# A change to a kernel

A Trainium2 kernel in raw Bass. Each change is traced through the code before it is run; then its result is given, and at the end why.

## The inputs

From the reference program:

~~~python
D_MODEL = 2048
BATCH = 1
SEQ = 256
DEPTH = 2
CHUNK = 64
Q_BLOCK = 128
HEAD_DIM = 128
EPS = 1e-6
A_HEADS = 6
A_DIM = A_HEADS * HEAD_DIM
B_HEADS = 6
B_Q_LORA = 512
B_KV_LORA = 256
B_NOPE = 128
B_ROPE = 64
B_V = 128
B_DIM = B_HEADS * B_V
ROPE_THETA = 10000.0
C_HEADS = 4
C_QK = 64
C_V = 2 * C_QK
C_DIM = C_HEADS * C_V
REL_BUCKETS = 32
REL_MAX_DIST = 128
D_MIX = A_DIM + B_DIM + C_DIM
IN_SIZES = (A_DIM, A_DIM, A_DIM, A_HEADS, A_DIM,
            B_Q_LORA, B_KV_LORA, B_ROPE, B_DIM,
            2 * C_HEADS * C_QK, 2 * C_HEADS * C_QK, C_DIM, C_DIM)
IN_OFFSETS = tuple(int(v) for v in np.cumsum(IN_SIZES)[:-1])
N_IN = int(sum(IN_SIZES))
DEPTH_2 = 1
HEAD_DIM_2 = 64
D_MIX_2 = D_MODEL
N_HEADS_A = (D_MIX_2 // 2) // HEAD_DIM_2
N_KV_A = N_HEADS_A // 4
WINDOW = 128
N_PREV_A = WINDOW // CHUNK
N_HEADS_B = (D_MIX_2 // 2) // HEAD_DIM_2
N_PREV_B = 8
REL_CLIP = 128
N_REL = 2 * REL_CLIP + 1
DA_Q = N_HEADS_A * HEAD_DIM_2
DA_KV = N_KV_A * HEAD_DIM_2
def setup_inputs(seed=0):
    out = dict(first_inputs(seed))
    for name, value in second_inputs(seed + 1).items():
        if name != "x":
            out[name + "_2"] = value
    return out
def setup_inputs(seed=0):
    import zlib
    import numpy as np
    out = dict(_drawn_inputs(seed))
    spreads = {}
    factors = {'norm_g': 3.295,
     'mla_q_norm_g': 8.0,
     'mla_kv_norm_g': 8.0,
     'lambda_q1': 4.225,
     'lambda_q2': 3.047,
     'lambda_k2': 3.991,
     'diff_subln_g': 7.998,
     'g_mix_2': 7.823,
     'sinks_a_2': 4.769,
     'rel_bias_b_2': 2.917,
     'g_out_a_2': 7.029,
     'g_out_b_2': 8.0,
     'g_ffn_2': 5.356,
     'b_router_group_2': 8.0,
     'b_router_expert_2': 6.731,
     'g_final_2': 8.435,
     'b_ada_final_2': 2.886}
    for name, (base, spread) in spreads.items():
        noise = np.random.default_rng([zlib.crc32(name.encode()), seed]).standard_normal(out[name].shape)
        drawn = base * np.exp(spread * noise) if base else spread * noise
        out[name] = __import__('jax').numpy.asarray(drawn.astype(out[name].dtype))
    for name, factor in factors.items():
        out[name] = (out[name] * factor).astype(out[name].dtype)
    return out
~~~

## The kernel

This version passes the check below. Parts that the changes do not touch are left out, as marked.

~~~python
from contextlib import ExitStack
import math
import numpy as np
import concourse.bass as bass
from concourse import mybir
F32 = mybir.dt.float32
F32R = mybir.dt.float32r
I32 = mybir.dt.int32
ALU = mybir.AluOpType
ACT = mybir.ActivationFunctionType
AX = mybir.AxisListType
P = 128
T = 256
TT = T // P
D = 2048
KT = D // P
# ... lines 17 to 23 left out
AHEAD = 2
ADA_PIECES = 64
REL_LEN = P + T
HALF = CHUNK_ELEMS // 2
LOWEST = -3e38
MASKED = -1e30
# ... lines 30 to 36 stand in the diff
N_PAR = _at
class Tally:
    def __init__(self):
        self.order = {}
    def add(self, sem, event, it=0):
        table = self.order.setdefault(sem, {})
        assert (event, it) not in table, (sem, event, it)
        table[event, it] = len(table) + 1
    def at(self, sem, event, it=0, each=1):
        return each * self.order[sem][event, it]
class Chain:
    def __init__(self, eng, sem, start=0, it=0, per_iteration=0):
        self.eng, self.sem, self.n = eng, sem, 0
        self.start, self.it, self.per = start, it, per_iteration
    def link(self, ins):
        self.n += 1
        ins.then_inc(self.sem, 1)
        self.eng.wait_ge(self.sem, self.it * self.per + (self.start + self.n))
# ... lines 55 to 61 left out
def over_rms(pool, chain, sums, pair, mean, half, out):
    chain.link(pool.tensor_tensor(pair, sums[:, :, 0:2], sums[:, :, 2:4], ALU.add))
    chain.link(pool.tensor_tensor(mean, pair[:, :, 0], pair[:, :, 1], ALU.add))
# ... lines 65 to 153 left out
def first_parameters(norm_g, qn_g, kvn_g, b_forget, lams, subln_g, w_in):
    par = np.zeros((P, DEPTH, N_PAR), np.float32)
    lam = np.zeros((P, DEPTH, 256), np.float32)
    def put(name, l, a):
        par[:, l, PAR[name][0]:PAR[name][1]] = a
    for l in range(DEPTH):
# ... lines 160 to 166 stand in the diff
        put("lam_init", l, lam_init)
        put("one_minus", l, 1.0 - lam_init)
        put("w_f", l, w_in[l][:, 2304:2310].reshape(KT, P, 6).transpose(1, 0, 2).reshape(P, KT * 6))
    return par, lam
def with_followers(pieces, followers, tail):
# ... lines 172 to 186 left out
def layer_schedule():
    pieces = [("tok", b, g) for b in range(4) for g in range(4)]
# ... lines 189 to 237 left out
    at = steps.index(("subnorm", 3))
# ... lines 239 to 271 left out
def psum_plan(flat, tally):
# ... lines 273 to 281 left out
    for l, s in flat:
        kind = s[0]
# ... lines 284 to 286 left out
        elif kind == "x_rows":
            take(s, 7)
        elif kind == "piece":
            what = s[2]
            if what in ("tok", "out") and s[4] == 0:
# ... lines 292 to 303 left out
                take(("low_norm", j))
        elif kind == "rope":
            take(s)
        elif kind == "score":
            take(s, 4 + n_score % 2)
# ... lines 309 to 315 stand in the diff
    return bass.AP(tensor=ap.tensor, offset=ap.offset, ap=[list(a) for a in ap.ap] + [[0, n]])
def repeated_column(column, n=P):
    return bass.AP(tensor=column.tensor, offset=column.offset, ap=[list(column.ap[0]), [0, n]])
def row_of_ones(ident, h):
    return repeated_column(ident[0:6, h:h + 1])
# ... lines 321 to 326 left out
def first_block(nc, whole, ctx, d, x, ssq_x, c0, mod):
    steps = layer_schedule()
    flat = all_steps()
    tally = Tally()
# ... lines 331 to 363 left out
    for l, s in flat:
        kind = s[0]
        if kind == "squares":
            for t in range(TT):
                tally.add("squared", (s[1], t), l)
            if s[1] == 3 and l < DEPTH:
                tally.add("rstd", "x", l)
        elif kind == "prepare":
            tally.add("forget_weights", 0, l)
        elif kind == "x_rows":
            tally.add("diag", "x", l)
        elif kind == "split_x":
            tally.add("h_head", s[1], l)
            tally.add("h_tail", s[1], l)
        elif kind == "low_stats":
            tally.add("rstd", "low", l)
# ... lines 380 to 382 left out
                tally.add("low_head", j, l)
                tally.add("low_tail", j, l)
        elif kind == "mixed":
            tally.add("m_head", s[1], l)
            tally.add("m_tail", s[1], l)
# ... lines 388 to 394 stand in the diff
            tally.add("shifted", s[1:], l)
            tally.add("exped", s[1:], l)
            if s[1] != "C" or s[3] == 1:
                tally.add("probs", s[1:3], l)
        elif kind == "subnorm":
# ... lines 400 to 405 left out
    at = tally.at
    sem = {}
    names = list(tally.order) + ["act_chain", "dve_chain", "pool_chain", "x_in", "consts", "setup_act", "setup_dve",
                                 "setup_pe", "rel_out", "rel_in", "bias"]
    for name in names:
        sem[name] = whole.enter_context(nc.semaphore(f"b1_{name}"))
    def sb(name, shape, dt=F32):
        return ctx.enter_context(nc.sbuf_tensor(f"s1_{name}", shape, dt))
# ... lines 414 to 417 left out
    h_head = sb("h_head", [P, KT, T], F32R)
    h_tail = sb("h_tail", [P, KT, T], F32R)
    mixed = sb("mixed", [P, KT, T])
    par = sb("par", [P, DEPTH, N_PAR])
    rrow = sb("rrow", [P, T])
# ... lines 423 to 425 left out
    wf_head = sb("wf_head", [P, 96], F32R)
    wf_tail = sb("wf_tail", [P, 96], F32R)
    diag = sb("diag", [P, 4, P])
    ssq_pair = sb("ssq_pair", [P, TT, 2])
    ssq = sb("ssq", [P, 8])
    rstd = sb("rstd", [P, 8])
    half = sb("half", [P, 8])
# ... lines 433 to 439 stand in the diff
    v_ab = sb("v_ab", [P, TT, 768])
    v_c = sb("v_c", [P, TT, 512])
    gate = sb("gate", [P, 3, T])
    gate_raw = sb("gate_raw", [P, T])
    nope_k = sb("nope_k", [P, 6, T])
# ... lines 445 to 452 left out
    onehot, rel_rows = s_buf[0:REL_BUCKETS, 0, :], nope_k[:, :, :].rearrange("p k c -> p (k c)")
    psum = [ctx.enter_context(nc.psum_tensor(f"b1_ps{b}", [P, 512], F32)) for b in range(8)]
    rel_dram = nc.dram_tensor("rel_rows_dram", [P, 4 * REL_LEN], F32, kind="Internal").ap()
    ident, ones, tri, eps = c0[:, 0:P], c0[:, P:2 * P], c0[:, 2 * P:3 * P], c0[:, 3 * P:3 * P + 1]
    cos, sin = c1[:, 0:T], c1[:, T:2 * T]
    fox_mask, chunk_mask = c1[:, 2 * T:3 * T], c1[:, 3 * T:4 * T]
    swap = c1[:, 4 * T:4 * T + P]
    cq_tok = mixed[:, 12:16, :].rearrange("p (t a) c -> p t (a c)", t=TT)
    ckv_tok = mixed[:, 10:12, :]
# ... lines 462 to 467 stand in the diff
    def full(eng, event, l):
        b = bank_of[event, l]
        eng.wait_ge(sem[f"full{b}"], at(f"full{b}", event, l))
        return psum[b]
    def piece_used(eng, i, l):
        if (i, l) in tally.order["used"]:
            eng.wait_ge(sem["used"], at("used", i, l))
        else:
            what = pieces[i][2]
            last = {"tok": pieces[i][2:4] + (1,), "out": pieces[i][2:4] + (1,), "feat": pieces[i][2:],
# ... lines 478 to 486 left out
    def freed(eng, event, l):
        b = bank_of[event, l]
        eng.wait_ge(sem[f"free{b}"], at(f"free{b}", event, l))
    def free_sem(event, l):
        return sem[f"free{bank_of[event, l]}"]
    def full_sem(event, l):
        return sem[f"full{bank_of[event, l]}"]
    def bank_for(pe, event, l):
        b = bank_of[event, l]
        order = list(tally.order[f"full{b}"])
        n = order.index((event, l))
        if n:
            pe.wait_ge(sem[f"free{b}"], at(f"free{b}", *order[n - 1]))
        return psum[b]
# ... lines 501 to 525 left out
    def _(sp):
# ... lines 527 to 535 left out
        def load_bias():
            sp.wait_ge(sem["rel_out"], 16)
# ... lines 538 to 553 left out
    def _(pool):
        pool.memset(half[:, :], -0.5).then_inc(sem["pool_chain"], 1)
        pool.wait_ge(sem["pool_chain"], 1)
        chain = Chain(pool, sem["pool_chain"], 1)
        for l in range(DEPTH):
# ... lines 559 to 565 left out
            pool.tensor_tensor(rstd[:, 0:2], ssq[:, 0:2], half[:, 0:2], ALU.pow).then_inc(sem["rstd"], 1)
# ... lines 567 to 574 left out
            pool.tensor_tensor(rstd[:, 2:6], ssq[:, 2:6], half[:, 2:6], ALU.pow).then_inc(sem["rstd"], 1)
# ... lines 576 to 581 left out
            ins.then_inc(sem["bias"], 1)
    @block.scalar
    def _(act):
        act.preload_act_table_set(ACT_SET)
        act.wait_ge(sem["consts"], 16 * CONST_LOADS)
        act.activation(c_col[:, 1, :], c_col[:, 0, :], ACT.Exp, scale=-1.0).then_inc(sem["setup_act"], 1)
# ... lines 588 to 591 left out
        act.dma_start(rel_dram, rel_rows).then_inc(sem["rel_out"], 16)
# ... lines 593 to 601 left out
        if True:
            chain = Chain(act, sem["act_chain"])
            split_head(0)
            for l, s in flat:
# ... lines 606 to 615 left out
                elif kind == "turn_x":
# ... lines 617 to 620 left out
                    for k in range(2):
                        f = 4 * n + k
                        ins = act.activation(mixed[:, f, :], ps[:, k * T:(k + 1) * T], ACT.Copy,
                                             scale=par_of("norm_g", l, f, f + 1))
                    ins.then_inc(free_sem(("turn_x", n, 0), l), 1)
                elif kind == "split_x":
# ... lines 627 to 629 left out
                    act.activation(h_head[:, sl, :], mixed[:, sl, :], ACT.Copy).then_inc(sem["h_head"], 1)
                elif kind == "x_rows":
                    ps = full(act, s, l)
                    act.activation(rrow[:, :], ps[:, 0:T], ACT.Copy).then_inc(free_sem(s, l), 1)
                elif kind == "piece":
# ... lines 635 to 639 left out
                    if what == "tok" and s[4] == 3:
                        b = s[3]
                        for t in range(TT):
                            ev = ("tok", b, t)
                            ps = full(act, ev, l)
                            if (b, t) == (0, 0):
                                act.wait_ge(sem["h_tail"], at("h_tail", 4, l))
# ... lines 647 to 649 left out
                            if (b, t) == (0, 0):
                                act.wait_ge(sem["squared"], at("squared", (3, 1), l))
                                act.wait_ge(sem["rstd"], at("rstd", "x", l))
# ... lines 653 to 665 left out
                            ins.then_inc(free_sem(ev, l), 1)
                    elif what == "low":
                        for u in range(4):
# ... lines 669 to 672 left out
                            for dst, src, scale in low_tiles(n):
                                where = nope_q[:, dst, :] if dst < 6 else nope_k[:, dst - 6, :] if dst < 12 \
                                    else rope[:, dst - 12, :]
                                ins = act.activation(where, ps[:, src * T:(src + 1) * T], ACT.Copy,
                                                     scale=bscale if scale else 1.0)
                            ins.then_inc(free_sem(ev, l), 1)
                    elif what == "lowv":
                        full(act, ("value", "A", 5), l)
                        for u in range(4):
                            ps = full(act, ("lowv", u), l)
                            act.activation(v_ab[:, u // 2, (u % 2) * 384:(u % 2) * 384 + 384], ps[:, 0:384],
                                           ACT.Copy).then_inc(free_sem(("lowv", u), l), 1)
                elif kind == "gate":
# ... lines 686 to 689 left out
                    freed(act, ev, l)
                    gs = gate[:, gate_slot(ev, l), :]
                    chain.link(act.activation(gs, gate_raw[:, :], ACT.Exp, scale=-1.0))
                    chain.link(act.activation(gs, gs, ACT.Ln, bias=1.0))
                    act.activation(gs, gs, ACT.Exp, scale=-1.0).then_inc(sem["sigmoid"], 1)
                elif kind == "low_norm":
                    for j in range(3):
                        ps = full(act, ("low_norm", j), l)
                        for k in range(2):
                            f = 2 * j + k
                            g = par_of("qn_g", l, f, f + 1) if f < 4 else par_of("kvn_g", l, f - 4, f - 3)
                            ins = act.activation(mixed[:, f, :], ps[:, k * T:(k + 1) * T], ACT.Copy, scale=g)
                        ins.then_inc(free_sem(("low_norm", j), l), 1)
                        freed(act, ("low_norm", j), l)
                        act.activation(low_head[:, 2 * j:2 * j + 2, :], mixed[:, 2 * j:2 * j + 2, :],
# ... lines 705 to 718 stand in the diff
                    sl = a % 2
                    act.activation(s_buf[:, sl, 0:P], s_buf[:, sl, 0:P], ACT.Exp, bias=stat[:, sl, 2:3],
                                   accum_out=stat[:, sl, 4:5])
                    act.activation(s_buf[:, sl, P:384], s_buf[:, sl, P:384], ACT.Exp, bias=stat[:, sl, 3:4],
                                   accum_out=stat[:, sl, 5:6]).then_inc(sem["exped"], 1)
                elif kind == "turn":
                    n = turn_no[s[1:]]
                    if n >= 2 or l:
                        last, l_last = before(turns, n - 2, l)
                        full(act, ("value",) + last[1:], l_last)
                    ps = full(act, s, l)
                    act.activation(p_t[:, n % 2, :], ps[:, 0:384], ACT.Copy).then_inc(free_sem(s, l), 1)
                elif kind == "subnorm":
                    ps = full(act, s, l)
                    act.activation(o_c[:, 2, :], ps[:, 0:T], ACT.Ln, bias=eps, scale=1.0 / P)\
                       .then_inc(free_sem(s, l), 1)
                    freed(act, s, l)
                    act.activation(o_c[:, 2, :], o_c[:, 2, :], ACT.Exp, scale=-0.5).then_inc(sem["orstd"], 1)
                elif kind == "mixed":
# ... lines 738 to 742 left out
                    sl = slice(*MIXED_TILES[g])
                    mixed_ready(act, sl.stop - 1, l)
                    act.activation((h_head if g else low_head)[:, sl, :], mixed[:, sl, :], ACT.Copy)\
# ... lines 746 to 748 left out
    def _(pe):
# ... lines 750 to 755 left out
        def three(out, head, tail, m_head, m_tail, first, last):
            pe.matmul(out, head, m_head, start=first, stop=False, skip_group_check=True)
            pe.matmul(out, head, m_tail, start=False, stop=False, skip_group_check=True)
            return pe.matmul(out, tail, m_head, start=False, stop=last, skip_group_check=True)
        pe.wait_ge(sem["x_in"], 16)
        if True:
            for l, s in flat:
                kind = s[0]
                if kind == "turn_x":
# ... lines 765 to 768 left out
                    for j in range(2):
# ... lines 770 to 774 left out
                        ins.then_inc(full_sem(("turn_x", n, j), l), 1)
                elif kind == "x_rows":
# ... lines 777 to 780 left out
                    ins.then_inc(full_sem(s, l), 1)
                elif kind == "piece":
# ... lines 783 to 787 left out
                    if what in ("tok", "out"):
                        n, g = s[3], s[4]
                        if what == "tok" and n == 0:
                            pe.wait_ge(sem["h_tail"], at("h_tail", (0, 2, 3, 4)[g], l))
                        if what == "out":
                            pe.wait_ge(sem["m_tail"], at("m_tail", g, l))
                        for part, t in ((0, 0), (0, 1), (1, 0), (1, 1)):
# ... lines 795 to 805 left out
                            if g == 3 and part:
                                ins.then_inc(full_sem(ev, l), 1)
                        if g < 3:
                            ins.then_inc(sem["used"], 1)
                    elif what == "feat":
# ... lines 811 to 817 left out
                        ins.then_inc(full_sem(ev, l), 1)
                    elif what == "low":
                        pe.wait_ge(sem["low_tail"], at("low_tail", 2, l))
                        for u in range(4):
# ... lines 822 to 835 left out
                            ins.then_inc(full_sem(ev, l), 1)
                    elif what == "lowv":
                        halves.second(None)
                        for u in range(4):
                            t, half_no = u // 2, u % 2
                            ev = ("lowv", u)
                            ps = bank_for(pe, ev, l)
                            for k in range(2):
                                cols = slice(k * 768 + half_no * 384, k * 768 + half_no * 384 + 384)
                                tok = slice(t * P, (t + 1) * P)
                                ins = three(ps[:, 0:384], low_head[:, 4 + k, tok], low_tail[:, 4 + k, tok],
# ... lines 847 to 849 left out
                            ins.then_inc(full_sem(ev, l), 1)
                elif kind == "low_norm":
                    pe.wait_ge(sem["diag"], at("diag", "low", l))
                    for j in range(3):
                        ev = ("low_norm", j)
                        ps = bank_for(pe, ev, l)
# ... lines 856 to 859 left out
                                    ckv_tok[:, t, (f - 4) * P:(f - 3) * P]
                                col = k * T + t * P
                                ins = pe.matmul(ps[:, col:col + P], src, diag[:, (0 if f < 4 else 2) + t, :],
                                                start=True, stop=True)
                        ins.then_inc(full_sem(ev, l), 1)
# ... lines 865 to 884 stand in the diff
                    ps = bank_for(pe, s, l)
                    pe.matmul(ps[:, 0:T], swap, rope[:, j, :], start=True, stop=True)\
                        .then_inc(full_sem(s, l), 1)
                elif kind == "score":
                    _, name, h, j = s
# ... lines 890 to 896 stand in the diff
                        pe.wait_ge(sem["roped"], at("roped", 3, l))
                        r = slice(64 * (h % 2), 64 * (h % 2) + 64)
                        pairs = [(nope_q[:, h, :], nope_k[:, h, :]), (rope[r, h // 2, :], rope[r, 3, :])]
                    else:
                        freed(pe, ("feat", "cq", h), l)
                        freed(pe, ("feat", "ck", h), l)
                        r = slice(64 * j, 64 * j + 64)
                        pairs = [(qk[r, h % 2, 0, :], qk[r, h % 2, 1, :])]
                    ps = bank_for(pe, s, l)
                    for t, out, n_keys in ((0, slice(0, P), P), (1, slice(P, 384), T)):
# ... lines 907 to 909 left out
                        if name == "A":
                            ins = pe.matmul(ps[:, out], row_of_ones(ident, h), ncum[:, 0:n_keys],
                                            start=False, stop=True)
                    ins.then_inc(full_sem(s, l), 1)
                elif kind == "turn":
                    pe.wait_ge(sem["probs"], at("probs", s[1:], l))
                    ps = bank_for(pe, s, l)
# ... lines 917 to 919 left out
                    ins.then_inc(full_sem(s, l), 1)
                elif kind == "value":
                    _, name, h = s
                    freed(pe, ("turn", name, h), l)
# ... lines 924 to 929 left out
                    pe.matmul(ps[:, P:T], v[:, 1, h * P:(h + 1) * P], p[:, T:384], start=False, stop=True,
                              skip_group_check=True).then_inc(full_sem(s, l), 1)
                elif kind == "subnorm":
                    pe.wait_ge(sem["osq"], at("osq", s[1], l))
                    ps = bank_for(pe, s, l)
                    pe.matmul(ps[:, 0:T], ones, o_c[:, 1, :], start=True, stop=True)\
                        .then_inc(full_sem(s, l), 1)
                elif kind == "ada_sum":
# ... lines 938 to 942 left out
                    ins.then_inc(full_sem(s, l), 1)
                elif kind == "ada_turn":
# ... lines 945 to 948 left out
                    ins.then_inc(full_sem(s, l), 1)
            x_done(pe, DEPTH - 1)
    @block.vector
    def _(dve):
# ... lines 953 to 956 left out
        chain = Chain(dve, sem["dve_chain"])
# ... lines 958 to 986 left out
        if True:
            split_tail(0)
            for l, s in flat:
# ... lines 990 to 996 left out
                elif kind == "turn_x":
# ... lines 998 to 1003 left out
                    ins.then_inc(free_sem(("turn_x", n, 1), l), 1)
                elif kind == "split_x":
                    j = s[1]
                    sl = slice(*SPLIT_TILES[j])
                    dve.wait_ge(sem["h_head"], at("h_head", j, l))
                    dve.tensor_tensor(h_tail[:, sl, :], mixed[:, sl, :], h_head[:, sl, :].bitcast(F32),
                                      ALU.subtract).then_inc(sem["h_tail"], 1)
                elif kind == "x_rows":
                    dve.wait_ge(sem["rstd"], at("rstd", "x", l))
# ... lines 1013 to 1015 left out
                elif kind == "piece":
# ... lines 1017 to 1021 left out
                    if what == "feat" and s[3] in ("aq", "ak", "cq", "ck", "kr"):
# ... lines 1023 to 1029 left out
                        if name[1] == "q":
                            dve.scalar_tensor_tensor(out=out, in0=ps[:, 0:T], scalar=(128 if name[0] == "a" else 64) ** -0.5, in1=rrow[:, :], op0=ALU.mult, op1=ALU.mult)\
                               .then_inc(free_sem(ev, l), 1)
                        else:
                            dve.tensor_tensor(out, ps[:, 0:T], rrow[:, :], ALU.mult).then_inc(free_sem(ev, l), 1)
                    if what == "out" and s[4] == 3:
                        n = s[3]
                        for t in range(TT):
                            ps = full(dve, ("out", n, t), l)
                            xs = x[:, t, n * 512:(n + 1) * 512]
                            dve.tensor_tensor(xs, ps[:, :], xs, ALU.add).then_inc(free_sem(("out", n, t), l), 1)
                elif kind == "gate":
# ... lines 1042 to 1048 left out
                    dve.tensor_scalar(gate_raw[:, :], gate_raw[:, :], -43.0, None, ALU.max)\
                       .then_inc(free_sem(ev, l), 1)
# ... lines 1051 to 1071 left out
                elif kind == "ada_turn":
                    ps = full(dve, s, l)
                    at_mod = slice(l * 4 + s[1], l * 4 + s[1] + 1)
                    dve.tensor_tensor(mod[:, at_mod, :].rearrange("p a (g c) -> p (a g) c", c=4),
                                      ps[:, :].rearrange("p (c g u) -> p g c u", c=4, g=4)[:, :, :, 0],
                                      ada_bias[:, at_mod, :].rearrange("p a (g c) -> p (a g) c", c=4), ALU.add)\
                       .then_inc(free_sem(s, l), 1)
                elif kind == "low_stats":
                    dve.wait_ge(sem["rstd"], at("rstd", "low", l))
                    full(dve, ("x_rows",), l)
                    for m in range(4):
                        ins = dve.tensor_scalar(diag[:, m, :], ident, rstd[:, 2 + m:3 + m], None, ALU.mult)
                    ins.then_inc(sem["diag"], 1)
                elif kind == "low_norm":
                    for j in range(3):
                        dve.wait_ge(sem["low_head"], at("low_head", j, l))
                        sl = slice(2 * j, 2 * j + 2)
                        dve.tensor_tensor(low_tail[:, sl, :], mixed[:, sl, :], low_head[:, sl, :].bitcast(F32),
# ... lines 1090 to 1108 stand in the diff
                        dve.wait_ge(sem["roped"], at("roped", j - 1, l))
                    ps = full(dve, s, l)
                    dve.tensor_tensor(o_c[:, 0, :], ps[:, 0:T], sin, ALU.mult).then_inc(free_sem(s, l), 1)
                    chain.link(dve.tensor_tensor(o_c[:, 1, :], rope[:, j, :], cos, ALU.mult))
                    dve.tensor_tensor(rope[:, j, :], o_c[:, 0, :], o_c[:, 1, :], ALU.add)\
                       .then_inc(sem["roped"], 1)
                elif kind == "score":
# ... lines 1116 to 1121 left out
                    bias = {"A": fox_mask, "B": chunk_mask, "C": c_bias[:, h % 4, :]}[name]
                    if s[1:] == ("C", 0, 0):
                        dve.wait_ge(sem["bias"], 1)
                    ps = full(dve, s, l)
                    dve.memset(carrier[:, 0:1], 0.0)
                    dve.tensor_tensor_reduce(out=s_buf[:, sl, 0:P], in0=ps[:, 0:P], in1=bias[:, P:T], scale=1.0,
                                             scalar=LOWEST, op0=ALU.add, op1=ALU.max,
                                             accum_out=stat[:, sl, 0:1])
                    dve.tensor_tensor_reduce(out=s_buf[:, sl, P:384], in0=ps[:, P:384], in1=bias, scale=1.0,
                                             scalar=LOWEST, op0=ALU.add, op1=ALU.max,
                                             accum_out=stat[:, sl, 1:2]).then_inc(free_sem(s, l), 1)
                    freed(dve, s, l)
# ... lines 1134 to 1154 left out
                elif kind == "value":
                    _, name, h = s
                    ps = full(dve, s, l)
                    if name == "C":
# ... lines 1159 to 1162 left out
                        dve.tensor_copy(o_c[:, 0, :], ps[:, 0:T]).then_inc(free_sem(s, l), 1)
# ... lines 1164 to 1166 left out
                    else:
                        ev = ("feat", name.lower() + "g", h)
                        dve.wait_ge(sem["gate"], at("gate", ev, l))
                        dve.tensor_tensor(mixed[:, h + (6 if name == "B" else 0), :], ps[:, 0:T],
                                          gate[:, gate_slot(ev, l), :], ALU.mult).then_inc(free_sem(s, l), 1)
# ... lines 1172 to 1180 left out
                elif kind == "mixed":
# ... lines 1182 to 1185 left out
                    dve.tensor_tensor(tail[:, sl, :], mixed[:, sl, :], head[:, sl, :].bitcast(F32),
                                      ALU.subtract).then_inc(sem["m_tail"], 1)
# ... lines 1188 to 1217 left out
    at = steps.index(("onorm", "B"))
# ... lines 1219 to 1221 left out
def second_attention(nc, whole, ctx, d, x, ssq_x, c0, mod, mod_dram, turned):
    steps = second_schedule()
    tally = Tally()
# ... lines 1225 to 1237 left out
        kind = s[0]
# ... lines 1239 to 1276 left out
        kind = s[0]
# ... lines 1278 to 1292 left out
    at = tally.at
    sem = {name: whole.enter_context(nc.semaphore(f"b2_{name}"))
           for name in list(tally.order) + ["dve_chain", "pool_chain", "consts", "first_normed", "rel_in"]}
    sem["mod_rows"] = turned
    def sb(name, shape, dt=F32):
        return ctx.enter_context(nc.sbuf_tensor(f"s2_{name}", shape, dt))
# ... lines 1299 to 1301 left out
    h_head = sb("h_head", [P, KT, T], F32R)
    h_tail = sb("h_tail", [P, KT, T], F32R)
# ... lines 1304 to 1309 left out
    rstd = sb("rstd", [P, 4])
# ... lines 1311 to 1327 left out
    ident, ones, eps = c0[:, 0:P], c0[:, P:2 * P], c0[:, 3 * P:3 * P + 1]
    band, chunk_mask = c2[:, 0:T], c2[:, T:2 * T]
    g_mix, sinks, out_gain = par[:, 0:16], par[:, 16:32], par[:, 32:48]
    shift, scale = mod[:, 0, :], mod[:, 1, :]
    x_tiles = x[:, :, :].rearrange("p t (k f) -> p t k f", k=KT)
    def full(eng, event):
        b = bank_of[event]
        eng.wait_ge(sem[f"full{b}"], at(f"full{b}", event))
        return psum[b]
    def freed(eng, event):
        b = bank_of[event]
        eng.wait_ge(sem[f"free{b}"], at(f"free{b}", event))
    def free_sem(event):
        return sem[f"free{bank_of[event]}"]
    def full_sem(event):
        return sem[f"full{bank_of[event]}"]
    def bank_for(pe, event):
        b = bank_of[event]
        order = list(tally.order[f"full{b}"])
        n = order.index((event, 0))
        if n:
            pe.wait_ge(sem[f"free{b}"], at(f"free{b}", order[n - 1][0]))
        return psum[b]
# ... lines 1351 to 1385 left out
    def _(pool):
        pool.memset(half[:, :], -0.5).then_inc(sem["pool_chain"], 1)
        chain = Chain(pool, sem["pool_chain"], 1)
        over_rms(pool, chain, ssq_x, ssq_pair[:, :, :], ssq[:, 2:4], half[:, 2:4], rstd[:, 2:4])\
            .then_inc(sem["rstd"], 1)
        pool.wait_ge(sem["squared"], at("squared", 0))
        chain.link(pool.tensor_scalar(ssq[:, 0:2], ssq[:, 0:2], 1.0 / D, EPS, ALU.mult, ALU.add))
        pool.tensor_tensor(rstd[:, 0:2], ssq[:, 0:2], half[:, 0:2], ALU.pow).then_inc(sem["rstd"], 1)
# ... lines 1394 to 1397 left out
        ins.then_inc(sem["bias"], 1)
    @block.scalar
    def _(act):
        act.preload_act_table_set(ACT_SET)
        act.wait_ge(sem["mod_rows"], 2)
        act.activation(mod_t[:, :], psum[7][:, 0:P], ACT.Copy).then_inc(sem["mod_rows"], 1)
# ... lines 1404 to 1410 left out
        for s in steps:
            kind = s[0]
            if kind == "norm":
# ... lines 1414 to 1420 left out
                for j in range(8):
                    if j % 2 == 0:
                        ps = full(act, ("norm", j))
                        for k in range(2):
                            f = 2 * j + k
                            ins = act.activation(mixed[:, f, :], ps[:, k * T:(k + 1) * T], ACT.Identity,
                                                 scale=gain[:, f:f + 1], bias=shift[:, f:f + 1])
                        ins.then_inc(free_sem(("norm", j)), 1)
                    freed(act, ("norm", j))
                    act.activation(h_head[:, 2 * j:2 * j + 2, :], mixed[:, 2 * j:2 * j + 2, :], ACT.Copy)\
                       .then_inc(sem["h_head"], 1)
            elif kind == "piece":
# ... lines 1433 to 1436 left out
                if s[2:] == ("va", 1):
                    for t in range(TT):
                        ps = full(act, ("va", t))
                        act.activation(v[:, t, 0:256], ps[:, 0:256], ACT.Copy).then_inc(free_sem(("va", t)), 1)
                elif what == "tok" and s[4] == 3:
                    for t in range(TT):
# ... lines 1443 to 1445 left out
                        act.activation(v[:, t, lo:lo + 512], ps[:, :], ACT.Copy).then_inc(free_sem(ev), 1)
                elif what == "feat":
# ... lines 1448 to 1454 left out
                    act.activation(dst[:, t % 2, :], ps[:, 0:T], ACT.Copy,
                                   scale=0.125 if name[0] == "q" else 1.0).then_inc(free_sem(ev), 1)
            elif kind == "score":
# ... lines 1458 to 1460 left out
                if name == "A":
# ... lines 1462 to 1466 left out
                    act.activation(slope_bias[:, sl, :], band, ACT.Copy, scale=-slope).then_inc(sem["slope"], 1)
# ... lines 1468 to 1470 left out
                if name == "A":
                    act.activation(stat[:, sl, 0:2], stat[:, sl, 2:4], ACT.Exp,
                                   bias=sinks[:, 2 * t + j:2 * t + j + 1])
                act.activation(s_buf[:, sl, P:384], s_buf[:, sl, P:384], ACT.Exp, bias=stat[:, sl, 3:4],
                               accum_out=stat[:, sl, 5:6]).then_inc(sem["exped"], 1)
            elif kind == "turn":
# ... lines 1477 to 1480 left out
                act.activation(p_t[:, n % 4, :], ps[:, 0:384], ACT.Copy).then_inc(free_sem(s), 1)
            elif kind == "value":
                _, name, t = s
                ps = full(act, s)
                act.activation(mixed[:, t + (8 if name == "B" else 0), :], ps[:, 0:T], ACT.Copy)\
                   .then_inc(free_sem(s), 1)
            elif kind == "onorm":
# ... lines 1488 to 1495 left out
                act.activation(o_rstd[:, :], ps[:, 0:T], ACT.Ln, bias=eps, scale=1.0 / 1024)\
                   .then_inc(free_sem(s), 1)
                freed(act, s)
                act.activation(o_rstd[:, :], o_rstd[:, :], ACT.Exp, scale=-0.5).then_inc(sem["orstd"], 1)
# ... lines 1500 to 1515 left out
    def _(pe):
        def three(out, head, tail, m_head, m_tail, first, last):
            pe.matmul(out, head, m_head, start=first, stop=False, skip_group_check=True)
            pe.matmul(out, head, m_tail, start=False, stop=False, skip_group_check=True)
            return pe.matmul(out, tail, m_head, start=False, stop=last, skip_group_check=True)
        pe.transpose(psum[7][:, 0:P], mod[:, :, :].rearrange("p a k -> p (a k)"), ident).then_inc(sem["mod_rows"], 1)
        for s in steps:
            kind = s[0]
            if kind == "norm":
                pe.wait_ge(sem["diag"], 1)
                for j in range(8):
# ... lines 1527 to 1532 left out
                    ins.then_inc(full_sem(("norm", j)), 1)
            elif kind == "piece":
# ... lines 1535 to 1538 left out
                if i == 0:
                    pe.wait_ge(sem["h_tail"], at("h_tail", 7))
                if what == "feat":
# ... lines 1542 to 1548 left out
                    ins.then_inc(full_sem(ev), 1)
                else:
# ... lines 1551 to 1556 left out
                    for part, t in ((0, 0), (0, 1), (1, 0), (1, 1)):
                        ev = ("va", t) if what == "va" else (what, s[3], t)
                        ps = bank_for(pe, ev) if g == 0 and part == 0 else psum[bank_of[ev]]
                        tok = slice(t * P, (t + 1) * P)
# ... lines 1561 to 1567 left out
                        if g == last and part:
                            ins.then_inc(full_sem(ev), 1)
                    if g < last:
                        ins.then_inc(sem["used"], 1)
            elif kind == "score":
# ... lines 1573 to 1585 left out
                pe.matmul(ps[:, P:384], q[:, P:T], k[:, :], start=True, stop=True).then_inc(full_sem(s), 1)
            elif kind == "turn":
# ... lines 1588 to 1592 left out
                ins.then_inc(full_sem(s), 1)
            elif kind == "value":
# ... lines 1595 to 1609 left out
                ins.then_inc(full_sem(s), 1)
            elif kind == "onorm":
# ... lines 1612 to 1615 left out
                ins.then_inc(full_sem(s), 1)
    @block.vector
    def _(dve):
        chain = Chain(dve, sem["dve_chain"])
# ... lines 1620 to 1627 left out
        for s in steps:
            kind = s[0]
            if kind == "norm":
                dve.wait_ge(sem["gate_row"], 16)
                dve.wait_ge(sem["rstd"], at("rstd", "first"))
# ... lines 1633 to 1640 left out
                dve.wait_ge(sem["rstd"], at("rstd", 0))
# ... lines 1642 to 1645 left out
                for j in range(1, 8, 2):
# ... lines 1647 to 1651 left out
                    ins.then_inc(free_sem(("norm", j)), 1)
                    freed(dve, ("norm", j))
                    for m in (j - 1, j):
                        dve.wait_ge(sem["h_head"], at("h_head", m))
                        sl = slice(2 * m, 2 * m + 2)
                        dve.tensor_tensor(h_tail[:, sl, :], mixed[:, sl, :], h_head[:, sl, :].bitcast(F32),
                                          ALU.subtract).then_inc(sem["h_tail"], 1)
            elif kind == "piece":
# ... lines 1660 to 1663 left out
                if what == "out" and s[4] == 3:
                    n = s[3]
                    dve.wait_ge(sem["gate_row"], 32)
                    for t in range(TT):
# ... lines 1668 to 1671 left out
                        dve.tensor_tensor(gated[:, t, :], ps[:, :], gate_row[:, cols], ALU.mult)\
                           .then_inc(free_sem(("out", n, t)), 1)
# ... lines 1674 to 1676 left out
            elif kind == "score":
# ... lines 1678 to 1682 left out
                if name == "A":
                    dve.wait_ge(sem["slope"], a + 1)
                    bias = slope_bias[:, sl, :]
                else:
                    if (t, j) == (0, 0):
                        dve.wait_ge(sem["bias"], 1)
                    bias = rel[:, 2 * t + j, :]
# ... lines 1690 to 1692 left out
                dve.tensor_tensor_reduce(out=s_buf[:, sl, P:384], in0=ps[:, P:384], in1=bias, scale=1.0,
                                         scalar=LOWEST, op0=ALU.add, op1=ALU.max,
                                         accum_out=stat[:, sl, 1:2]).then_inc(free_sem(s), 1)
# ... lines 1696 to 1720 left out
            elif kind == "mixed":
# ... lines 1722 to 1724 left out
                dve.tensor_tensor(h_tail[:, sl, :], mixed[:, sl, :], h_head[:, sl, :].bitcast(F32),
                                  ALU.subtract).then_inc(sem["m_tail"], 1)
# ... lines 1727 to 1738 left out
def experts(nc, whole, ctx, d, x, ssq_x, c0, mod, mod_dram, out):
# ... lines 1740 to 1743 left out
    sem = {n: whole.enter_context(nc.semaphore(f"b3_{n}")) for n in sem_names}
    arrived = [whole.enter_context(nc.semaphore(f"b3_arrived{c}")) for c in range(PIECES_E)]
    def sb(name, shape, dt=F32):
        return ctx.enter_context(nc.sbuf_tensor(f"s3_{name}", shape, dt))
# ... lines 1748 to 1762 left out
    rstd = sb("rstd", [P, 4])
# ... lines 1764 to 1780 left out
    ident, ones = c0[:, 0:P], c0[:, P:2 * P]
# ... lines 1782 to 1786 left out
    shift, scale = mod[:, 3, :], mod[:, 4, :]
# ... lines 1788 to 1840 left out
    def _(pool):
# ... lines 1842 to 1844 left out
        chain = Chain(pool, sem["pool_chain"], 3)
        over_rms(pool, chain, ssq_x, ssq_pair[:, :, :], ssq[:, 0:2], half[:, 0:2], rstd[:, 0:2])\
            .then_inc(sem["rstd"], 1)
        pool.wait_ge(sem["squared"], 1)
        over_rms(pool, chain, ssq_x, ssq_pair[:, :, :], ssq[:, 2:4], half[:, 2:4], rstd[:, 2:4])\
            .then_inc(sem["rstd"], 1)
    @block.scalar
    def _(act):
        act.preload_act_table_set(ACT_SET)
        act.wait_ge(sem["affine"], 1)
        for j in range(0, 8, 2):
            act.wait_ge(sem["normed"], j + 1)
            for k in range(2):
                f = 2 * j + k
                ins = act.activation(h_t[:, f, :], psum[:, j % 4, k * T:(k + 1) * T], ACT.Identity,
                                     scale=gain[:, f:f + 1], bias=shift[:, f:f + 1])
            ins.then_inc(sem["read_a"], 1)
        def x_heads(k):
            for t in range(TT):
                ins = act.activation(x_head[:, k % X_SPLITS, t, :], x_tiles[:, t, k, :], ACT.Copy,
                                     scale=rstd[:, t:t + 1])
# ... lines 1866 to 1869 left out
        act.wait_ge(sem["rstd"], 1)
# ... lines 1871 to 1876 left out
        for k in range(X_SPLITS, KT + 2):
# ... lines 1878 to 1880 left out
            for m in gathers_read(k, 0):
                act.wait_ge(sem["gathered"], m + 1)
                act.activation(picked[:, m, 0:PICKED], psum[:, m % 4, :], ACT.Identity,
                               scale=gain[:, m:m + 1], bias=shift[:, m:m + 1]).then_inc(sem["read_a"], 1)
# ... lines 1885 to 2020 left out
    def _(dve):
        chain = Chain(dve, sem["dve_chain"])
        link = chain.link
# ... lines 2024 to 2027 left out
        dve.wait_ge(sem["rstd"], 1)
# ... lines 2029 to 2067 left out
        link(dve.scalar_tensor_tensor(out=el, in0=r3(6), scalar=MASKED, in1=el, op0=ALU.mult, op1=ALU.add))
# ... lines 2069 to 2189 left out
        dve.wait_ge(sem["rstd"], 2)
# ... lines 2191 to 2267 left out
def build(nc, d, out):
    with ExitStack() as ctx:
        x = ctx.enter_context(nc.sbuf_tensor("x_tokens", [P, TT, D], F32))
        ssq_x = ctx.enter_context(nc.sbuf_tensor("ssq_x", [P, TT, 4], F32))
        c0 = ctx.enter_context(nc.sbuf_tensor("c0_sb", [P, 3 * P + 1], F32))
        mod = ctx.enter_context(nc.sbuf_tensor("mod", [P, 8, KT], F32))
# ... lines 2274 to 2280 left out
~~~

## The check

Each version is built for the chip and then run in the instruction-level simulator with its race detector on. The run must end, and the outputs must be finite and agree with the reference within bounds. A version can fail by a data race, a semaphore race, a deadlock, NaN or inf, wrong values, a read of memory that it has not written, or a refusal by the build. The simulator fills memory that was never written with NaN and refuses most reads of bytes that still belong to an earlier tile.

## Change 1, to the kernel above

~~~diff
--- before.py
+++ after.py
@@ -30,7 +30,7 @@
 ACT_SET = "natural_log_exp_and_others"
 PAR = {}
 _at = 0
-for _name, _n in (("norm_g", 16), ("qn_g", 4), ("kvn_g", 2), ("b_forget", 6),
+for _name, _n in (("norm_g", 16), ("qn_g", 4), ("kvn_g", 2), ("b_forget", 1),
                   ("subln_g", 1), ("lam_init", 1), ("one_minus", 1), ("w_f", 96)):
     PAR[_name] = (_at, _at + _n)
     _at += _n
@@ -160,7 +160,7 @@
         put("norm_g", l, norm_g[l].reshape(KT, P).T)
         put("qn_g", l, qn_g[l].reshape(4, P).T)
         put("kvn_g", l, kvn_g[l].reshape(2, P).T)
-        put("b_forget", l, b_forget[l][None, :])
+        put("b_forget", l, np.pad(b_forget[l], (0, P - 6))[:, None])
         lam[:, l, :] = np.concatenate([v[l] for v in lams])[None, :]
         put("subln_g", l, subln_g[l][:, None])
         lam_init = 0.8 - 0.6 * math.exp(-0.3 * l)
@@ -309,7 +309,7 @@
             n_score += 1
         elif kind in ("turn", "subnorm", "ada_sum", "ada_turn"):
             take(s, 6)
-        elif kind in ("value", "forget", "cumsum"):
+        elif kind in ("value", "forget"):
             take(s, 7)
     return where
 def repeated(ap, n):
@@ -388,7 +388,8 @@
         elif kind == "forget":
             tally.add("f_abs", 0, l)
             tally.add("f_ln", 0, l)
-            tally.add("logf", 0, l)
+        elif kind == "cumsum":
+            tally.add("decay", 0, l)
         elif kind == "rope":
             tally.add("roped", s[1], l)
         elif kind == "score":
@@ -433,7 +434,6 @@
     carrier = sb("carrier", [P, 3])
     low_head = sb("low_head", [P, 6, T], F32R)
     low_tail = sb("low_tail", [P, 6, T], F32R)
-    fbuf = sb("fbuf", [P, 5, 12])
     ncum = sb("ncum", [6, T])
     lams = sb("lam", [P, DEPTH, 8])
     qk = sb("qk", [P, 2, 2, T])
@@ -462,6 +462,8 @@
     nope_q = mixed[:, 6:12, :]
     rope = mixed[:, 12:16, :]
     x_tiles = x[:, :, :].rearrange("p t (k f) -> p t k f", k=KT)
+    def f_row(n):
+        return nope_k[0:6, n, :]
     def par_of(name, l, lo=0, hi=None):
         a, b = PAR[name]
         return par[:, l, a + lo:(b if hi is None else a + hi)]
@@ -705,14 +707,11 @@
                                        ACT.Copy).then_inc(sem["low_head"], 1)
                 elif kind == "forget":
                     act.wait_ge(sem["f_abs"], at("f_abs", 0, l))
-                    chain.link(act.activation(fbuf[:, 3, :], fbuf[:, 2, :], ACT.Exp, scale=-1.0))
-                    act.activation(fbuf[:, 4, :], fbuf[:, 3, :], ACT.Ln, bias=1.0).then_inc(sem["f_ln"], 1)
+                    chain.link(act.activation(f_row(3), f_row(2), ACT.Exp, scale=-1.0))
+                    act.activation(f_row(4), f_row(3), ACT.Ln, bias=1.0).then_inc(sem["f_ln"], 1)
                 elif kind == "ada_sum":
                     ps = full(act, s, l)
                     act.activation(ada_acc[:, 0:512], ps[:, :], ACT.Copy).then_inc(free_sem(s, l), 1)
-                elif kind == "cumsum":
-                    ps = full(act, s, l)
-                    act.activation(ncum[:, :], ps[0:6, 0:T], ACT.Copy, scale=-1.0).then_inc(free_sem(s, l), 1)
                 elif kind == "score":
                     a = score_no[s[1:]]
                     act.wait_ge(sem["shifted"], at("shifted", s[1:], l))
@@ -865,20 +864,10 @@
                 elif kind == "forget":
                     pe.wait_ge(sem["forget_weights"], at("forget_weights", 0, l))
                     ps = bank_for(pe, s, l)
-                    for t in range(TT):
-                        for k in range(KT):
-                            tok = slice(t * P, (t + 1) * P)
-                            ins = three(ps[:, 6 * t:6 * t + 6], h_head[:, k, tok], h_tail[:, k, tok],
-                                        wf_head[:, 6 * k:6 * k + 6], wf_tail[:, 6 * k:6 * k + 6],
-                                        k == 0, k == KT - 1)
+                    for k in range(KT):
+                        ins = three(ps[0:6, 0:T], wf_head[:, 6 * k:6 * k + 6], wf_tail[:, 6 * k:6 * k + 6],
+                                    h_head[:, k, :], h_tail[:, k, :], k == 0, k == KT - 1)
                     ins.then_inc(full_sem(s, l), 1)
-                elif kind == "cumsum":
-                    pe.wait_ge(sem["logf"], at("logf", 0, l))
-                    ps = bank_for(pe, s, l)
-                    pe.matmul(ps[0:6, 0:P], fbuf[:, 0, 0:6], tri, start=True, stop=True)
-                    pe.matmul(ps[0:6, P:T], fbuf[:, 0, 0:6], ones, start=True, stop=False)
-                    pe.matmul(ps[0:6, P:T], fbuf[:, 0, 6:12], tri, start=False, stop=True)\
-                        .then_inc(full_sem(s, l), 1)
                 elif kind == "rope":
                     j = s[1]
                     freed(pe, ("feat", "kr", 0) if j == 3 else ("low", (6 + j) // 4, (6 + j) % 4), l)
@@ -890,7 +879,7 @@
                     if name == "A":
                         freed(pe, ("feat", "aq", h), l)
                         freed(pe, ("feat", "ak", h), l)
-                        freed(pe, ("cumsum",), l)
+                        pe.wait_ge(sem["decay"], at("decay", 0, l))
                         pairs = [(qk[:, h % 2, 0, :], qk[:, h % 2, 1, :])]
                     elif name == "B":
                         freed(pe, ("low", 2, 3), l)
@@ -1090,19 +1079,20 @@
                                           ALU.subtract).then_inc(sem["low_tail"], 1)
                 elif kind == "forget":
                     ps = full(dve, s, l)
-                    for t in range(TT):
-                        ins = dve.scalar_tensor_tensor(out=fbuf[:, 1, 6 * t:6 * t + 6], in0=ps[:, 6 * t:6 * t + 6],
-                                                       scalar=rstd[:, t:t + 1], in1=par_of("b_forget", l),
-                                                       op0=ALU.mult, op1=ALU.add)
-                    ins.then_inc(free_sem(s, l), 1)
+                    freed(dve, ("x_rows",), l)
+                    dve.wait_ge(sem["rel_out"], 16)
+                    dve.tensor_tensor(f_row(0), ps[0:6, 0:T], rrow[0:6, :], ALU.mult).then_inc(free_sem(s, l), 1)
                     freed(dve, s, l)
-                    dve.tensor_scalar(fbuf[:, 0, :], fbuf[:, 1, :], 0.0, None, ALU.min)
-                    dve.scalar_tensor_tensor(out=fbuf[:, 2, :], in0=fbuf[:, 1, :], scalar=-1.0, in1=fbuf[:, 1, :],
+                    bias = par_of("b_forget", l)[0:6, :]
+                    dve.tensor_scalar(f_row(1), f_row(0), bias, 0.0, ALU.add, ALU.min)
+                    chain.link(dve.tensor_scalar(f_row(0), f_row(0), bias, None, ALU.add))
+                    dve.scalar_tensor_tensor(out=f_row(2), in0=f_row(0), scalar=-1.0, in1=f_row(0),
                                              op0=ALU.mult, op1=ALU.max).then_inc(sem["f_abs"], 1)
+                elif kind == "cumsum":
                     dve.wait_ge(sem["f_ln"], at("f_ln", 0, l))
                     dve.wait_ge(sem["f_abs"], at("f_abs", 0, l))
-                    dve.tensor_tensor(fbuf[:, 0, :], fbuf[:, 0, :], fbuf[:, 4, :], ALU.subtract)\
-                       .then_inc(sem["logf"], 1)
+                    dve.tensor_tensor_scan(out=ncum[:, :], data0=f_row(4), data1=f_row(1), initial=0.0,
+                                           op0=ALU.add, op1=ALU.subtract).then_inc(sem["decay"], 1)
                 elif kind == "rope":
                     j = s[1]
                     if j:
~~~

### Trace

1. The hunks in order.
- Parameter table: `b_forget` shrinks from 6 columns to 1, so later offsets and `N_PAR` fall by 5.
- `first_parameters`: the bias goes down partitions 0..5 of one column.
- `psum_plan`: `cumsum` no longer takes bank 7.
- Tally: `logf` is replaced by `decay`, added at `cumsum`.
- `fbuf` is removed, and `f_row(n)` is `nope_k[0:6, n, :]`.
- ScalarE: Exp and Ln run on rows 3 and 4; the `cumsum` copy to `ncum` is dropped.
- TensorE: `forget` writes `ps[0:6, 0:T]`; the `cumsum` matmuls are dropped.
- TensorE score A waits on `decay` in place of free of `cumsum`.
- VectorE: rewritten `forget`, and a scan in `cumsum` that writes `ncum`.

2. Does the new column get the right values? `put` writes `par[:, l, a:a+1]`, shape (128, 1), from `np.pad(b_forget[l], (0, P - 6))[:, None]`, which is 6 + 122 = 128 rows by 1. The shapes agree. The reader takes `par_of("b_forget", l)[0:6, :]`, shape [6, 1], with head h on partition h. `w_f` and the others are fetched by name from `PAR`, so the shift by 5 carries over.

3. Is the `forget` matmul the same product, transposed? `three(out, head, tail, m_head, m_tail, ...)` now gets `wf_head[:, 6*k:6*k+6]` as stationary, [128, 6], and `h_head[:, k, :]` as moving, [128, 256]. At k = 0 the start flag is on the first of three matmuls; k = 7 adds; k = 15 stops on the third. The terms are head·head, head·tail and tail·head, as before with the two sides exchanged. The output is 6 partitions by 256 fp32, 1 KiB, within bank 7. Its start partition is 0, and one accumulation group is open, so the flag clears nothing that is still being summed. The weights are still guarded by `forget_weights`. The old form needed the same tiles of `h_head` and `h_tail`, and the tok piece with g = 3 waits for `h_tail` index 4.

4. Is the row scaling right? The old code scaled token partition p by `rstd[:, t:t + 1]`. Tokens now lie along the free axis, and the code multiplies by `rrow[0:6, :]`. The feat branch uses `rrow[:, :]` on [feature, token] outputs in the same sense, so each row holds the token factors. The write is `act.activation(rrow[:, :], ps[:, 0:T], ACT.Copy).then_inc(free_sem(s, l), 1)` in `x_rows`, and `freed(dve, ("x_rows",), l)` waits for exactly that increment.

5. Can that wait deadlock? ScalarE copies `rrow` after TensorE's `x_rows`, which depends on `diag` from VectorE's own `x_rows` step. If `forget` came before `x_rows` in the schedule, VectorE would wait on a later step of its own. The body of `layer_schedule` is left out, so the printed lines do not show the order. `x_rows` is a step feeding the feat pieces, and nothing printed puts `forget` ahead of it. This stays a residual risk.

6. Are the operands legal? `dve.tensor_tensor(f_row(0), ps[0:6, 0:T], rrow[0:6, :], ALU.mult)` has one PSUM input and one SBUF input. The Trainium skill's page "PSUM — Partial Sum Buffer" allows at most one tensor input from PSUM. All SBUF operands start at partition 0, so no two SBUF inputs start in different quadrants, and the hang condition of "VectorE: DVE Perf Modes" is not met. The scan's two inputs, rows 4 and 1, are SBUF fp32 at partition 0.

7. Same-engine hazards on VectorE. Row 0 is written, then `freed(dve, s, l)` waits on that instruction's own increment, which closes the read after write. Next, `f_row(1)` reads row 0, and the linked `tensor_scalar` overwrites row 0 in place. Could that write overtake the earlier read? The vector page says the next op does not start until the pipe empties, and its warning concerns a later read seeing stale data, whereas here the later instruction writes. An in-place op with identical input and output patterns has no partial overlap. The third op reads the new row 0 after `chain.link` has waited. The added link only raises the chain's own count, since `self.n` is counted as the code is emitted.

8. ScalarE's side: it waits `f_abs`, raised by the op that writes row 2. `chain.link` separates Exp into row 3 from Ln reading row 3. Ln raises `f_ln`. VectorE's `cumsum` waits `f_ln` for row 4 and `f_abs`; the latter is raised after row 1's write on the same in-order queue. Both scan inputs are therefore complete.

9. Is the scan's arithmetic right? Row 1 is min(f, 0) and row 4 is ln(1 + exp(-|f|)), so log-sigmoid is row 1 minus row 4. The old `ncum` was minus its running sum. The scan forms (row 4 + state) - row 1 from initial 0.0. Token 0 gives r4 - r1 = -logf(0); token 1 adds -logf(1); token 128 continues straight across the old tile boundary; token 255 holds the full sum. Sign and layout [6, 256] match `ncum[:, 0:n_keys]`. The Trainium skill does not give the scan's operand order; the reading above is the one under which the names `op0` and `op1` apply in turn.

10. Bytes of `nope_k`: earlier tenants. `rel_rows` covers all of it, 4 × 384 = 1536 = 6 × 256 words. ScalarE sends it out with `act.dma_start(rel_dram, rel_rows).then_inc(sem["rel_out"], 16)` before its loop. VectorE's first row write follows `dve.wait_ge(sem["rel_out"], 16)`, the full count that "DMA: Bandwidth & Descriptors" requires. ScalarE's write to row 3 follows `f_abs`, hence that wait too. On the second layer the count is already reached.

11. Layer 1 against layer 0's readers: B scores read `nope_k[:, h, :]` and A scores read `ncum`. VectorE's layer 1 `forget` starts with `full(dve, s, l)`, raised by a TensorE matmul issued after all of them. Matmuls complete in program order, so both the row writes and the new `ncum` are ordered behind those reads.

12. Later tenant: `low` writes `nope_k[:, dst - 6, :]` on ScalarE. Could it reach rows 1 and 4 before the scan reads them? TensorE's `low` waits `low_tail` at index 2, raised by VectorE in `low_norm`. If `cumsum` stands before `low_norm` on VectorE, the chain scan, `low_tail`, matmul, `full`, write is closed. If it stood after, other waits would have to close it, and that part of the schedule is left out. The `lowv` branch waits for `("value", "A", 5)`, and A scores need `decay`, so the attention of A is meant to lie ahead of at least that step.

13. Waits of the removed blocks. `freed(pe, ("cumsum",), l)` goes together with `take` for `cumsum`; score A has `pe.wait_ge(sem["decay"], at("decay", 0, l))`, values 1 and 2, raised once per layer. The semaphore is created from `tally.order`. `logf` has no printed waiter left. In bank 7, `value` now follows `forget` directly, and `bank_for` takes the predecessor from the table, whose free is raised by VectorE's read of the PSUM.

14. Weighing: arithmetic, shapes and operand rules agree, and every new read has a printed wait. The riskiest new access is the reuse of `nope_k`. Its earlier tenant is closed by `dve.wait_ge(sem["rel_out"], 16)` and its layer 1 reuse by `full(dve, s, l)`. The later tenant rests on the step order, as does the `x_rows` wait; were either order wrong, a race on `nope_k` or a deadlock would come first. No printed line shows either, so the forecast is a pass.

Verdict before the run: it passes the check (chance of passing: 77 in 100).

### Result

The version passed the check. It also gave the right result on a Trainium2 chip.

## Why change 1 passed

A near version failed with a data race:

~~~text
RaceCondition: Single-core race (core 0)
WRITE(s1_nope_k) without proper synchronization with prior op READ(s1_nope_k) that updates b1_rel_out to 16, but this WRITE only waited on b1_rel_out >= 0. The prior op is SDMA packets on HWDGE queue of Activation (qActDynamicHW) engines 0,1,2,3,4,5,6,7,8,9,10,11,12,13,14,15 (#0 on engine 0).
Prior Instruction I-664 : ACT DMACopy out=[dt.float32@rel_rows_dram_set:[[1536, 128], [1, 1536]]] in=[dt.float32@s1_nope_k_set:[[1536, 128], [1, 1536]]] queue=qActDynamicHW mode=Copy oob_is_err=True cce_op=AluOpType.bypass single_packet=False ant_dge_precooked=True  update:S[b1_rel_out]+=16
[cut]
~~~

From that version to this one:

~~~diff
--- before.py
+++ after.py
@@ -1081,4 +1081,5 @@
                     ps = full(dve, s, l)
                     freed(dve, ("x_rows",), l)
+                    dve.wait_ge(sem["rel_out"], 16)
                     dve.tensor_tensor(f_row(0), ps[0:6, 0:T], rrow[0:6, :], ALU.mult).then_inc(free_sem(s, l), 1)
                     freed(dve, s, l)
~~~

The riskiest new access is VectorE's first write to `f_row(0)`. `f_row` is `nope_k[0:6, n, :]`, and `rel_rows` is a view of all of `nope_k`: 4 × 384 = 1536 = 6 × 256 words per partition. ScalarE sends that view out with `act.dma_start(rel_dram, rel_rows).then_inc(sem["rel_out"], 16)`. Issuing the DMA does not show that it has read its source.

Here `dve.wait_ge(sem["rel_out"], 16)` stands before the write. The rule comes from the DMA skill page: only the full 16 means that all data has landed.

The near version lacks only that line. Its message names I-664, the DMA reading `s1_nope_k`, and a write that "only waited on b1_rel_out >= 0". The writer's id is not printed; it is likely the `dve.tensor_tensor(f_row(0), ...)` that follows the missing wait. The other waits there, `full(dve, s, l)` and `freed(dve, ("x_rows",), l)`, did not cover the DMA.

ScalarE's write to row 3 comes after `f_abs`, so it inherits the wait. Before the change `forget` wrote `fbuf`, so VectorE did not touch these bytes there. Of what guarded the `low` writes to `nope_k`, the printed lines show only SP's `sp.wait_ge(sem["rel_out"], 16)` in `load_bias`.

The near version on a chip: not run.

The trace in hindsight. The forecast was right. Step 10 decided it: it found the earlier tenant of `nope_k` and the closing wait, and its 4 × 384 = 1536 = 6 × 256 recounts correctly.

Step 7 is false where it says "the next op does not start until the pipe empties". The same page adds that an op which is not held starts earlier, and by its model these partition-0 operands give no hold. The in-place write of row 0 therefore rested on less than claimed; the race detector accepted it.

Steps 5, 12 and 13 rested on left-out schedule lines, step 13 where "`value` now follows `forget` directly" in bank 7. Step 9 assumed the scan's operand order. The pass settles that no deadlock or detected race arose, and that the scan's values are right.

To carry over. When scratch rows move into a buffer that was the source of an earlier DMA, check that each engine that writes the new rows is ordered after that DMA's full completion count (here 16), for example by its own wait or by one that it inherits, even if the DMA was issued long before.
